# A change to a kernel

A Trainium2 kernel in Tile for eight cores. Each change is traced through the code before it is run; then its result is given, and at the end why.

## The inputs

From the reference program:

~~~python
D_MODEL = 2048
BATCH = 1
SEQ = 256
DEPTH = 2
HEAD_DIM = 128
Q_BLOCK = 128
GRID_W = 64
ROPE_THETA = 10000.0
NORM_EPS = 1e-6
NEG_INF = -1e30
A_HEADS = 8
DILATED_BRANCHES = ((128, 1), (512, 4), (2048, 16))
B_Q_HEADS = 8
B_KV_HEADS = 2
B_GROUP = B_Q_HEADS // B_KV_HEADS
C_HEADS = 16
C_Q_RANK = 512
C_KV_RANK = 512
C_NOPE_DIM = 128
C_ROPE_DIM = 64
C_V_DIM = 128
D_FF = 5632
CONV_WIDTH = 3
A_QKV_COLS = 3 * A_HEADS * HEAD_DIM
B_Q_COLS = B_Q_HEADS * HEAD_DIM
B_KV_COLS = B_KV_HEADS * HEAD_DIM
IN0_COLS = A_QKV_COLS + B_Q_COLS + 2 * B_KV_COLS
MIX0_WIDTH = (A_HEADS + B_Q_HEADS) * HEAD_DIM
IN1_COLS = C_Q_RANK + C_KV_RANK + C_ROPE_DIM
MIX1_WIDTH = C_HEADS * C_V_DIM
kernel_name = 'hybrid_dilated_gqa_mla_convglu_encoder'
~~~

The reference program's inputs, by name, type and shape, before any split over the cores:

~~~text
x: bfloat16 [1, 256, 2048]
l0_mix_pre: bfloat16 [2048]
l0_w_in: bfloat16 [2048, 4608]
l0_q_norm: bfloat16 [128]
l0_k_norm: bfloat16 [128]
l0_w_out: bfloat16 [2048, 2048]
l0_mix_post: bfloat16 [2048]
l0_ffn_pre: bfloat16 [2048]
l0_w_up: bfloat16 [2048, 11264]
l0_conv_w: bfloat16 [3, 5632]
l0_conv_b: bfloat16 [5632]
l0_w_down: bfloat16 [5632, 2048]
l0_ffn_post: bfloat16 [2048]
l1_mix_pre: bfloat16 [2048]
l1_w_in: bfloat16 [2048, 1088]
l1_q_a_norm: bfloat16 [512]
l1_kv_a_norm: bfloat16 [512]
l1_w_uq: bfloat16 [512, 3072]
l1_w_ukv: bfloat16 [512, 4096]
l1_w_out: bfloat16 [2048, 2048]
l1_mix_post: bfloat16 [2048]
l1_ffn_pre: bfloat16 [2048]
l1_w_up: bfloat16 [2048, 11264]
l1_conv_w: bfloat16 [3, 5632]
l1_conv_b: bfloat16 [5632]
l1_w_down: bfloat16 [5632, 2048]
l1_ffn_post: bfloat16 [2048]
~~~

## The kernel

This version passes the check below. Parts that the changes do not touch are left out, as marked.

~~~python
import numpy as np
import concourse.bass as bass
import concourse.tile as tile
from concourse import mybir
BF = mybir.dt.bfloat16
F16 = mybir.dt.float16
F32 = mybir.dt.float32
AF = mybir.ActivationFunctionType
ALU = mybir.AluOpType
AX = mybir.AxisListType
GROUPS = [list(range(8))]
ALL8 = ("core_a", "core_b", "hbm")
EPS = 1e-6
D = 2048
NC16 = 16
FF = 704
ACT_SCALE = 1.0 / 16.0
# ... lines 18 to 33 left out
def _tables():
    pos = np.arange(256)
    ca, sa = _rope_np(pos, 128)
# ... lines 37 to 54 left out
    fold = np.zeros((128, 128), np.float32)
    for k in range(128):
        fold[k, k % 64] = 1.0
        fold[k, 64 + k % 64] = 1.0
    f = lambda a: np.ascontiguousarray(a.astype(np.float32))
    return dict(ropea=f(ra), ropeb=f(rb), logc=f(logc), ropeq=f(ropeq), ropek=f(ropek), ident=f(np.concatenate([ident, fold], 1)))
def kernel(tc, ins, outs):
# ... lines 62 to 67 left out
    with es:
        wp = es.enter_context(tc.sbuf_pool(name="wp", bufs=1))
        cp = es.enter_context(tc.sbuf_pool(name="cp", bufs=1))
        ap_ = es.enter_context(tc.sbuf_pool(name="act", bufs=1))
        tp = es.enter_context(tc.sbuf_pool(name="tmp", bufs=2))
        pp = es.enter_context(tc.psum_pool(name="pp", bufs=1))
        def big(shape, dt=F32, name="pbig"):
            return pp.tile(shape, dt, tag="big", bufs=6, name=name)
        def warm(n):
            if n:
                t = big([128, 512], name="warm")
                for _ in range(n):
                    nc.tensor.matmul(t[:], wsrc[:, 0:128], wsrc[:], start=True, stop=True)
        flip = [0]
        def small(shape, dt=F32, name="psml"):
            flip[0] ^= 1
# ... lines 84 to 94 stand in the diff
        def gate(d, target):
            if target is not None:
                tc.add_manual_dep(d.ins, target.ins.name, SYNC)
            return d
        def exchange(dst, src, **kw):
            dst, src = dst[:], src[:]
            s = cc.sems[next(semi)]
            n = cc.remote_dma_broadcast_einops(dst, src, remote_sem=s, **kw)
            cc.wait_inc(s, n, acquire=[dst])
        def a2a(h, k, st):
            s = cc.sems[next(semi)]
            n = cc.remote_dma_broadcast_einops(rsb[h][k][:], snd[h][k][:], remote_sem=s, rearrange="R p S c t -> S p R c t")
            cc.wait_inc(s, n, acquire=[rsb[h][k][:]])
        bg = []
        def tick():
            for e in list(bg):
                e[1] -= 1
                if e[1] <= 0:
                    try:
                        e[1] = next(e[0])
                    except StopIteration:
                        bg.remove(e)
        def spawn(g, wait=1):
            bg.append([g, wait])
        def run(*gens):
            for g in gens:
                next(g, None)
        nc.scalar.preload_act_table_set("natural_log_exp_and_others")
        idf = cp.tile([128, 256], F32, name="idf")
        nc.scalar.dma_start(out=idf[:], in_=dr["ident"][:, :])
        gp0r = cp.tile([16, 128], BF, name="gp0r")
        nc.scalar.dma_start(out=gp0r[:], in_=ins["l0_mix_pre"][:].rearrange("(c p) -> c p", p=128))
        gvr = cp.tile([128, 128], BF, name="gvr")
        vecs = ["l0_mix_pre", "l0_mix_post", "l0_ffn_pre", "l0_ffn_post", "l1_mix_pre", "l1_mix_post", "l1_ffn_pre", "l1_ffn_post"]
        x_in = ins["x"][0]
        xt = wp.tile([128, 2, 2048], BF, tag="s0", name="xt")
        for cg in range(4):
# ... lines 132 to 137 left out
        for kg in range(4):
# ... lines 139 to 152 left out
        wo0 = wp.tile([128, 2, 2048], BF, tag="wo", name="wo0")
        wor = ins["l0_w_out"].rearrange("(s r) d -> r s d", s=2)
        nc.sync.dma_start(out=wo0[:], in_=wor[bass.ds(pid * 128, 128), :, :])
        def load_up_kg(L, kg, g=None, g2=None):
            w = ins[f"l{L}_w_up"]
            t = wp.tile([128, 4, 2 * FF], BF, tag="wup", bufs=4, name=f"wup{L}")
            rows = w[kg * 512 : kg * 512 + 512, :].rearrange("(c p) d -> p c d", p=128)
            parts = [((0, 640), (64, 640)), ((640, 704), (0, 64)), ((704, 1408), (5632, FF))]
            def go(which, gt):
                for i in which:
                    (a, e), (o, n) = parts[i]
                    gate(nc.sync.dma_start(out=t[:, :, a:e], in_=rows[:, :, bass.ds(pid * FF + o, n)]), gt)
            return t, go
        def load_down(L, g=None):
            w = ins[f"l{L}_w_down"]
            ts = []
            for j in range(3):
                t = wp.tile([128, 2, 2048], BF, tag=f"s{j}", name=f"wd{L}{j}")
                if j == 0:
                    nc.gpsimd.memset(t[64:128, 0, :], 0.0)
                    gate(nc.sync.dma_start(out=t[0:64, 0, :], in_=w[0:64, :]), g)
                    gate(nc.sync.dma_start(out=t[:, 1, :], in_=w[64:192, :]), g)
                else:
                    r0 = 64 + 128 * (2 * j - 1)
                    gate(nc.sync.dma_start(out=t[:], in_=w[r0 : r0 + 256, :].rearrange("(c p) d -> p c d", p=128)), g)
                ts.append(t)
            return ts
        junk_t = wp.tile([128, 2, 2048], BF, tag="wup", bufs=4, name="junk")
        wup0 = []
        for kg in range(3):
            t, go = load_up_kg(0, kg)
            go((0, 1, 2), None)
            wup0.append(t)
# ... lines 186 to 192 stand in the diff
        nc.gpsimd.tensor_scalar(gqkf[:, 0, :], gqk[:, 0, :], 128.0 ** -0.5, None, ALU.mult)
        nc.gpsimd.tensor_copy(gqkf[:, 1, :], gqk[:, 1, :])
        csg = cp.tile([128, 12, 128], F32, tag="u6", name="csg")
        cosg = csg[:, 0:4, :].rearrange("p (a b) d -> p a b d", a=2)
        sing = csg[:, 4:8, :].rearrange("p (a b) d -> p a b d", a=2)
        for tb in range(2):
            for i in range(2):
                nc.gpsimd.tensor_tensor(cosg[:, tb, i, :], ropeb[tb][:, 0, :], gqkf[:, i, :], ALU.mult)
                for s in range(2):
                    v4 = lambda a: a.rearrange("p (g s d) -> p g s d", g=2, s=2)
                    nc.gpsimd.tensor_tensor(
                        v4(sing[:, tb, i, :])[:, :, s, :], v4(ropeb[tb][:, 1, :])[:, :, s, :],
                        v4(gqkf[:, i, :])[:, :, 1 - s, :], ALU.mult)
        for v, nm in enumerate(vecs):
            nc.gpsimd.dma_start(out=gvr[16 * v : 16 * v + 16, :], in_=ins[nm][:].rearrange("(c p) -> c p", p=128))
        pvr = cp.tile([56, 128], BF, name="pvr")
        nc.gpsimd.memset(pvr[:], 0.0)
        for L in range(2):
            cw, cb = ins[f"l{L}_conv_w"], ins[f"l{L}_conv_b"]
# ... lines 212 to 214 left out
            nc.gpsimd.dma_start(out=pvr[r + 15 : r + 20, :], in_=cb[64:704].rearrange("(j p) -> j p", p=128))
            nc.gpsimd.dma_start(out=pvr[r + 20 : r + 23, 0:64], in_=cw[:, 0:64])
            nc.gpsimd.dma_start(out=pvr[r + 23 : r + 24, 0:64], in_=cb[0:64].rearrange("(j p) -> j p", p=64))
        for i, nm in enumerate(["l1_q_a_norm", "l1_kv_a_norm"]):
            nc.gpsimd.dma_start(out=pvr[48 + 4 * i : 52 + 4 * i, :], in_=ins[nm][:].rearrange("(c p) -> c p", p=128))
        idb = cp.tile([128, 128], BF, name="idb")
        nc.vector.tensor_copy(idb[:], idf[:, 0:128])
        idh = cp.tile([128, 256], F16, name="idh")
        nc.vector.tensor_copy(idh[:], idf[:])
        fold = idh[:, 128:256]
        ones = cp.tile([128, 128], BF, name="ones")
        nc.vector.memset(ones[:], 1.0)
        wsrc = cp.tile([128, 512], BF, name="wsrc")
# ... lines 228 to 232 left out
        epsq = cp.tile([128, 1], F32, name="epsq")
        nc.vector.memset(epsq[:], EPS * EPS)
        wx = cp.tile([128, 128], BF, name="wx")
        nc.vector.memset(wx[:], EPS * 512 / (256 * D))
        eps256 = cp.tile([128, 1], F32, name="eps256")
# ... lines 238 to 262 left out
        def hi_mm(c, which):
            w = win0[c // 4][:, c % 4, :, :]
            for tb in range(2):
                hi = xhi[:, c, tb * 128 : tb * 128 + 128]
                for k in which:
                    t, ws = {"B": (pB, w[:, 3:5, :]), "A": (pA, w[:, 0:2, :]), "V": (pV, w[:, 2:6:3, :])}[k]
                    nc.tensor.matmul(t[tb][:], hi, ws, start=(c == 0), stop=(c == 15 and k != "B"))
        ssx = cp.tile([128, 2], F32, name="ssx")
        r0 = cp.tile([128, 2], F32, name="r0")
        lnx = cp.tile([128, 2], F32, name="lnx")
        junk = junk_t
        for cg in range(4):
            xpose(cg)
        for cg in range(4):
            for hf in range(2):
                cs2 = range(4 * cg + 2 * hf, 4 * cg + 2 * hf + 2)
# ... lines 279 to 282 left out
                for c in cs2:
                    hi_mm(c, "A")
                for c in cs2:
                    hi_mm(c, "V")
        warm(7)
        for tb in range(2):
            nc.scalar.activation(junk[:, tb, :], xt[:, tb, :], AF.Square, accum_out=ssx[:, tb : tb + 1])
        nc.scalar.activation(lnx[:], ssx[:], AF.Ln, bias=epst[:], scale=1.0 / D)
        nc.scalar.activation(r0[:], lnx[:], AF.Exp, scale=-0.5)
        for tb in range(2):
            r = r0[:, tb : tb + 1]
            nc.vector.tensor_scalar(cosg[:, tb, :, :], cosg[:, tb, :, :], r, None, ALU.mult)
            nc.vector.tensor_scalar(sing[:, tb, :, :], sing[:, tb, :, :], r, None, ALU.mult)
        qkaT = ap_.tile([128, 2, 256], F16, tag="q1", name="qkaT")
        qkbT = ap_.tile([128, 2, 256], F32, tag="q2", name="qkbT")
        v0 = ap_.tile([128, 2, 2, 128], F16, tag="q3", name="v0")
        def swapped(t, w):
            n = 128 // w
# ... lines 301 to 307 stand in the diff
            t1, t2 = fa("t1a"), fa("t2a")
            nc.gpsimd.tensor_tensor(t1[:], qa[:], ropea[:, tb, 0, None, :].to_broadcast([128, 2, 128]), ALU.mult)
            nc.gpsimd.tensor_tensor(
                t2[:].rearrange("p i (s d) -> p i s d", s=2), swapped(qa, 64),
                ropea[:, tb, 1, :].rearrange("p (s d) -> p s d", s=2)[:, None, :, :].to_broadcast([128, 2, 2, 64]), ALU.mult)
            ra = tp.tile([128, 2, 128], F16, name="ra")
            nc.gpsimd.tensor_tensor(ra[:], t1[:], t2[:], ALU.add)
            yield
            pta = small([128, 2, 128], F16, name="pta")
            for i in range(2):
                nc.tensor.transpose(pta[:, i, :], ra[:, i, :], idh[:, 0:128])
            nc.scalar.copy(qkaT[:, :, tb * 128 : tb * 128 + 128], pta[:])
            yield
        def post_b_ssq(tb, ssq):
            r = r0[:, tb : tb + 1]
            for i in range(2):
                jk = tp.tile([128, 128], BF, name="jk")
                nc.scalar.activation(jk[:], pB[tb][:, i, :], AF.Square, scale=r, accum_out=ssq[:, i : i + 1])
            lq = tp.tile([128, 2], F32, name="lq0")
            nc.scalar.activation(lq[:], ssq[:], AF.Ln, bias=epst[:], scale=1.0 / 128)
            nc.scalar.activation(ssq[:], lq[:], AF.Exp, scale=-0.5)
        def post_b_rope(tb, tt):
            t4 = tp.tile([128, 2, 128], F32, tag="fb", bufs=5, name="t4")
            nc.vector.tensor_tensor(tt[:], pB[tb][:], cosg[:, tb, :, :], ALU.mult)
            nc.vector.tensor_tensor(
                t4[:].rearrange("p i (g s d) -> p (i g) s d", g=2, s=2), swapped(pB[tb], 32),
                sing[:, tb, :, :].rearrange("p i (g s d) -> p (i g) s d", g=2, s=2), ALU.mult)
            nc.vector.tensor_tensor(tt[:], tt[:], t4[:], ALU.add)
        def post_b_end(tb, tt, rq):
            rb = tp.tile([128, 2, 128], F32, tag="fb", bufs=5, name="rb")
            nc.scalar.activation(rb[:, 0, :], tt[:, 0, :], AF.Copy, scale=rq[:, 0:1])
            nc.vector.tensor_scalar(rb[:, 1, :], tt[:, 1, :], rq[:, 1:2], None, ALU.mult)
            yield
# ... lines 341 to 345 left out
        def attn(score, vget, oT, sl, sc=1.0, mask=None):
            ps = big([128, 256], name="ps")
            score(ps)
            if mask is not None:
                s = tp.tile([128, 256], F32, tag="fb", bufs=5, name="smask")
                nc.vector.scalar_tensor_tensor(s[:], ps[:], sc, mask, ALU.mult, ALU.add)
                src = s
            else:
                src = ps
            nm = tp.tile([128, 1], F32, tag="nm", bufs=4, name="nm")
            nc.vector.tensor_reduce(nm[:], src[:], AX.X, ALU.max, negate=True)
            p = tp.tile([128, 256], F16, tag="p", bufs=4, name="p")
            den = tp.tile([128, 1], F32, tag="den", bufs=4, name="den")
            nc.scalar.activation(p[:], src[:], AF.Exp, bias=nm[:], accum_out=den[:])
            yield
            nc.vector.reciprocal(den[:], den[:])
            nc.vector.tensor_scalar(p[:], p[:], den[:], None, ALU.mult)
            yield
            pt = big([128, 2, 128], F16, name="ptp")
            for kb in range(2):
                nc.tensor.transpose(pt[:, kb, :], p[:, kb * 128 : kb * 128 + 128], idh[:, 0:128])
            pts = tp.tile([128, 2, 128], F16, tag="pts", bufs=2, name="pts")
            nc.scalar.copy(pts[:], pt[:])
            yield
# ... lines 370 to 372 left out
            nc.vector.tensor_copy(oT[:, sl], po[:])
            yield
        snd = [[cp.tile([128, 8, 8, 16], F16, name=f"snd{h}{k}") for k in range(2)] for h in range(2)]
        def out_proj(h, kws, alloc, extra=None):
            st = {}
            c = 0
            for b, nb in enumerate((4, 4, 4, 2, 2)):
                po = alloc([128, nb, 128], name="pout")
                for ci in range(nb):
                    for i, (w, a) in enumerate(kws):
                        nc.tensor.matmul(po[:, ci, :], w[:, (c + ci) * 128 : (c + ci) * 128 + 128], a, start=(i == 0), stop=(i == len(kws) - 1))
                    if ci % 2 == 1:
                        tick()
# ... lines 386 to 400 stand in the diff
            per = chunks // ngrp
            for g in range(ngrp):
                for c in range(per):
                    last = c == per - 1 and (g == ngrp - 1 or not opened)
# ... lines 405 to 454 stand in the diff
        def ffn(L, wup, wd, outer_c, late, hook, between):
            bk = [[big([128, 4, 128], name="pu") for _ in range(3)] for h in range(2)]
            order = [("m", 5, 640)] + [("g", j, 128 * j) for j in range(5)] + [("v", j, 768 + 128 * j) for j in range(5)]
            def dst(h, n):
                return bk[h][n // 4][:, n % 4, :]
            def mm(h, n, c, st, sp):
                o = order[n][2]
                w = wup[c // 4][:, c % 4, o : o + 128]
                return nc.tensor.matmul(dst(h, n), w, agb[h][:, :, c, :], start=st, stop=sp)
            def up(h, n):
                for c in range(16):
# ... lines 466 to 477 stand in the diff
            def ids(h, js):
                for j in js:
                    nc.scalar.activation(t_of(h, j), gate_of(h, j), AF.Identity, bias=par(3, j), scale=par(1, j))
            def stts(h, js):
                for j in js:
                    g, t = gate_of(h, j), t_of(h, j)
                    nc.vector.scalar_tensor_tensor(t[:, 1:128], g[:, 0:127], par(0, j), t[:, 1:128], ALU.mult, ALU.add)
                    nc.vector.scalar_tensor_tensor(t[:, 0:127], g[:, 1:128], par(2, j), t[:, 0:127], ALU.mult, ALU.add)
# ... lines 486 to 488 left out
            def edge(h, js):
                for j in js:
                    t = t_of(h, j)
                    if h == 0:
                        nc.vector.scalar_tensor_tensor(t[:, 127:128], gate_of(1, j)[:, 0:1], par(2, j), t[:, 127:128], ALU.mult, ALU.add)
                    else:
                        nc.vector.scalar_tensor_tensor(t[:, 0:1], gate_of(0, j)[:, 127:128], par(0, j), t[:, 0:1], ALU.mult, ALU.add)
            def gelu(h, js):
                for j in js:
                    nc.scalar.activation(t_of(h, j), t_of(h, j), AF.Gelu)
# ... lines 499 to 505 stand in the diff
                sl = slice(h * 128, h * 128 + 128)
                return [(wd[0][:, 0, :], actm[:, sl])] + [(wd[(j + 1) // 2][:, (j + 1) % 2, :], acts[j][:, sl]) for j in range(5)]
            if outer_c:
                for i, t in enumerate(bk[0]):
                    e = 3 if i == 2 else 4
                    nc.tensor.matmul(t[:, 0:e, :], zrow[0:1, 0:128], zrow[0:1, 0 : 128 * e], start=True, stop=False)
                for kg in range(4):
                    for n in range(11):
                        for c in range(4 * kg, 4 * kg + 4):
# ... lines 515 to 517 left out
                        if kg == 0 and n == 0:
                            late(m)
                    if kg == 1:
                        hook(m)
            else:
                for n in range(11):
                    m = up(0, n)
                    tick()
                    if n == 2:
                        hook(m)
# ... lines 528 to 547 stand in the diff
            def extra(b):
                if b == 0:
                    taps(1, (1, 2))
                elif b == 1:
                    edge(1, (5, 0, 1, 2))
                elif b == 2:
                    gelu(1, (5, 0, 1, 2))
                    ids(1, (3, 4))
                elif b == 3:
# ... lines 557 to 574 stand in the diff
        def blk_gains():
            pgv = small([128, 128], BF, name="pgv")
            nc.tensor.transpose(pgv[:], gvr[:], idb[:])
# ... lines 578 to 584 stand in the diff
            for h in range(2):
                nc.scalar.copy(xres[h][:], pxs[:, :, 16 * h : 16 * h + 16])
        def blk_par():
            ppv = small([128, 56], BF, name="ppv")
            nc.tensor.transpose(ppv[:], pvr[:], idb[0:56, 0:56])
            nc.vector.tensor_copy(pvT[:], ppv[:])
            nc.vector.tensor_scalar(pvT[:, 48:56], pvT[:, 48:56], 16.0, None, ALU.mult)
        def unit0(i, qb):
            sl = slice(qb * 128, qb * 128 + 128)
            src = (qkaT, qkbT)[i]
            def score(ps):
                nc.tensor.matmul(ps[:], src[:, 0, sl], src[:, 1, :], start=True, stop=True)
# ... lines 597 to 602 stand in the diff
        post_b_ssq(1, rqs[1])
        post_b_rope(0, tts[0])
        run(pa[0])
        post_b_ssq(0, rqs[0])
        post_b_rope(1, tts[1])
        run(pa[1])
        pe_ = [post_b_end(0, tts[0], rqs[0]), post_b_end(1, tts[1], rqs[1])]
        run(pe_[0], pe_[1], pe_[0], pe_[1])
        run(pa[0])
        run(b0)
        warm(1)
        run(pa[1])
        warm(1)
        nc.scalar.activation(v0[:, 0, :, :], pV[0][:], AF.Copy, scale=r0[:, 0:1])
        run(a0, b0)
        nc.vector.tensor_scalar(v0[:, 1, :, :], pV[1][:], r0[:, 1:2], None, ALU.mult)
        run(a1, a0, b1)
        warm(2)
        run(b0)
        warm(3)
        run(a0)
        warm(2)
        run(a1, b0, b1, a0)
        warm(2)
# ... lines 627 to 643 stand in the diff
        t, go03 = load_up_kg(0, 3)
        wup0.append(t)
        wd0, win1 = [], []
        ropeq = cp.tile([128, 2, 256], F32, tag="lr", name="ropeq")
        ropek = cp.tile([128, 2, 16], F32, name="ropek")
        wuq = wp.tile([128, 4, 384], BF, tag="wuq", name="wuq")
        wuqr = wp.tile([128, 4, 256], BF, name="wuqr")
        wukv = wp.tile([128, 4, 2, 2, 128], BF, name="wukv")
        wo1 = wp.tile([128, 2, 2048], BF, tag="wo", name="wo1")
        def late_up0(g):
            go03((1, 0, 2), g)
        def load_in1(kg, g=None):
            t = wp.tile([128, 4, 1152], BF, tag="win", bufs=4, name="win1")
            rows = ins["l1_w_in"][kg * 512 : kg * 512 + 512, :].rearrange("(c p) d -> p c d", p=128)
# ... lines 658 to 660 left out
            win1.append(t)
        def load_rest(g):
# ... lines 663 to 665 left out
            wd0.extend(load_down(0, g))
            for kg in range(4):
                load_in1(kg)
            load_qkv1(None)
        def load_qkv1(g):
            gate(nc.sync.dma_start(out=wuq[:], in_=ins["l1_w_uq"].rearrange("(c p) d -> p c d", p=128)), g)
            for h in range(2):
                for dst, src, n in ((64 * h, 128, 64), (128 + 64 * h, 160, 32), (160 + 64 * h, 128, 32)):
                    nc.gpsimd.tensor_copy(wuqr[:, :, dst : dst + n], wuq[:, :, 192 * h + src : 192 * h + src + n])
            gate(nc.sync.dma_start(out=wukv[:], in_=ins["l1_w_ukv"].rearrange("(c p) (h s d) -> p c h s d", p=128, h=2, s=2)), g)
# ... lines 676 to 735 stand in the diff
        kn1 = [qk1[:, 2 + i, :] for i in range(2)]
        qr1t = ap_.tile([128, 2, 256], F16, tag="q3", name="qr1")
        qr1 = [qr1t[:, i, :] for i in range(2)]
        kr1 = ap_.tile([128, 256], F16, name="kr1")
        v1 = ap_.tile([128, 2, 2, 128], F16, tag="q1", name="v1")
# ... lines 741 to 751 stand in the diff
                    nc.tensor.matmul(pk[:, i, :], wukv[:, c, i, 0, :], A[:, :, 4 + c, :], start=(c == 0), stop=(c == 3))
            nc.scalar.copy(kn1[0][:, sl], pk[:, 0, :])
            return nc.vector.tensor_copy(kn1[1][:, sl], pk[:, 1, :])
        def v_part(h):
            pv = big([128, 2, 128], name="pvn")
            for c in range(4):
                nc.tensor.matmul(pv[:], ckv[h][:, c, :], wukv[:, c, :, 1, :], start=(c == 0), stop=(c == 3))
            nc.scalar.copy(v1[:, h, :, :], pv[:])
        def q_part(h):
            sl = slice(h * 128, h * 128 + 128)
            A = acb[h]
            pq = big([128, 4, 128], name="pq")
            for i, (w, o) in enumerate(((wuq, 0), (wuq, 192), (wuqr, 0), (wuqr, 128))):
                for c in range(4):
                    nc.tensor.matmul(pq[:, i, :], w[:, c, o : o + 128], A[:, :, c, :], start=(c == 0), stop=(c == 3))
            for i in range(2):
                nc.scalar.mul(qn1[i][:, sl], pq[:, i, :], s192)
            ta = tp.tile([128, 128], F32, name="ta")
            tb_ = tp.tile([128, 128], F32, name="tb_")
            nc.vector.tensor_tensor(ta[:], pq[:, 2, :], ropeq[:, 0, sl], ALU.mult)
            nc.vector.tensor_tensor(tb_[:], pq[:, 3, :], ropeq[:, 1, sl], ALU.mult)
            for i in range(2):
                ps_ = slice(64 * i, 64 * i + 64)
                nc.vector.tensor_tensor(qr1[i][ps_, sl], ta[ps_, :], tb_[ps_, :], ALU.add)
        oT1 = [ap_.tile([128, 256], F16, tag=f"oT{i}", name=f"oT1{i}") for i in range(2)]
        def unit1(i, qb):
            sl = slice(qb * 128, qb * 128 + 128)
            def score(ps):
# ... lines 780 to 810 stand in the diff
            xb = tp.tile([128, 2, 16, 8], BF, name="xb")
            nc.vector.tensor_copy(xb[:], xres[h][:].rearrange("p (j e) t -> p e t j", e=2))
            yield
            pf = small([128, 2, 128], BF, name="pf")
            for e in range(2):
                nc.tensor.transpose(pf[:, e, :], xb[:, e, :, :].rearrange("p t j -> p (t j)"), idb[:])
            nc.scalar.copy(fs[h][:].rearrange("p (e d) -> p e d", e=2), pf[:])
            fin = agb[h][:].rearrange("p r c t -> p r (c t)")
            exchange(fin, fs[h][:].bitcast(F16), repeat="R p f -> S p R f")
            dst = bass.AP(tensor=out.tensor, offset=out.offset + h * 128 * 2048, ap=[[256, 128], [16 * 2048, 8], [1, 256]])
            nc.sync.dma_start(out=dst, in_=fin.bitcast(BF))
            yield
        def tail(h):
            for _ in chain(h, 7, None, UN, None):
                yield 1
# ... lines 826 to 832 stand in the diff
        run(fin0, fin0)
        for _ in tail(1):
            pass
~~~

## The check

Each version is built for the chip and then run in the instruction-level simulator with its race detector on. The run must end, and the outputs must be finite and agree with the reference within bounds. A version can fail by a data race, a semaphore race, a deadlock, NaN or inf, wrong values, a read of memory that it has not written, or a refusal by the build. The simulator fills memory that was never written with NaN and refuses most reads of bytes that still belong to an earlier tile. Tile gives a tile its slot at its first write; tiles of one tag take their slots in the order in which the code first writes them, while other ready work may be reordered; a deadlock over slots is found when the kernel is built. The race detector takes semaphore waits and drains, with what follows from them, as order. Queue order serves between TensorE's matmuls and transposes, except in the row-tile case below; on another engine it does not order a compute instruction's write after an earlier compute instruction's read, whatever the distance. It also counts as data races, when nothing orders them, two engines on one PSUM bank and 32-partition quadrant, reads included; two matmuls from different row tiles of one tiling mode into one bank and quadrant; and two Pool instructions in which different Q7 cores both read or both write the same 16 partitions, the cores being counted from each operand's start partition. A wait on an engine's compute instruction covers its earlier compute instructions. Most reads of SBUF or PSUM bytes last written under another tensor's name are refused, padding included.

## Change 1, to the kernel above

~~~diff
--- before.py
+++ after.py
@@ -84,11 +84,12 @@
             return pp.tile(shape, dt, tag=("m", "ssq")[flip[0]], bufs=1, name=name)
         rsb = [[cp.tile([128, 8, 8, 16], F16, name=f"rsb{h}{k}") for k in range(2)] for h in range(2)]
         agb = [cp.tile([128, 8, 16, 16], F16, name=f"agb{h}") for h in range(2)]
+        r2b = [cp.tile([128, 8, 16], F32, name=f"r2b{h}") for h in range(2)]
         acb = [cp.tile([128, 8, 9, 16], F16, name=f"acb{h}") for h in range(2)]
         cc = es.enter_context(
-            tc.collective(replica_groups=GROUPS, shared_outs=[t[:] for t in rsb[0] + rsb[1] + agb + acb], sems=24)
+            tc.collective(replica_groups=GROUPS, shared_outs=[t[:] for t in rsb[0] + rsb[1] + agb + acb + r2b], sems=28)
         )
-        semi = iter(range(24))
+        semi = iter(range(28))
         ENG = mybir.EngineType
         es.enter_context(tc.manual_schedule(engines={ENG.PE, ENG.Activation, ENG.DVE, ENG.SP}))
         SYNC = mybir.DependencyInfo(mybir.DependencyClass.Sync, mybir.DependencyReason.DATA)
@@ -186,7 +187,7 @@
         gqk = cp.tile([128, 2, 128], BF, name="gqk")
         nc.gpsimd.dma_start(out=gqk[:, 0, :], in_=ins["l0_q_norm"][None, :].to_broadcast([128, 128]))
         nc.gpsimd.dma_start(out=gqk[:, 1, :], in_=ins["l0_k_norm"][None, :].to_broadcast([128, 128]))
-        ropeb = [tp.tile([128, 2, 128], F32, tag="fa", bufs=8, name="ropeb") for _ in range(2)]
+        ropeb = [tp.tile([128, 2, 128], F32, tag="fa", bufs=6, name="ropeb") for _ in range(2)]
         for tb in range(2):
             nc.gpsimd.dma_start(out=ropeb[tb][:], in_=dr["ropeb"][:, tb, :, :])
         gqkf = cp.tile([128, 2, 128], F32, name="gqkf")
@@ -301,7 +302,7 @@
             v = t[:].rearrange("p i (g s d) -> p (i g) s d", s=2, d=w)
             return bass.AP(tensor=v.tensor, offset=v.offset + w, ap=[v.ap[0], [2 * w, n], [-w, 2], [1, w]])
         def fa(name):
-            return tp.tile([128, 2, 128], F32, tag="fa", bufs=8, name=name)
+            return tp.tile([128, 2, 128], F32, tag="fa", bufs=6, name=name)
         def post_a(tb):
             qa = fa("qa")
             nc.scalar.activation(qa[:], pA[tb][:], AF.Copy, scale=r0[:, tb : tb + 1])
@@ -386,15 +387,16 @@
                 o = snd[h][c // 8][:, :, c % 8 : c % 8 + nb, :].rearrange("p r c t -> p c r t")
                 i_ = po[:].rearrange("p c (r t) -> p c r t", r=8)
                 if b % 2 == 0:
-                    nc.scalar.copy(o, i_)
+                    last = nc.scalar.copy(o, i_)
                 else:
-                    nc.vector.tensor_copy(o, i_)
+                    last = nc.vector.tensor_copy(o, i_)
                 c += nb
                 if extra is not None:
                     extra(b)
                 if b in (1, 4):
                     a2a(h, c // 8 - 1, st)
-        def rnorm(sq, chunks, scale, ngrp=1, eps=None, ps=None):
+            return last
+        def rnorm(sq, chunks, scale, ngrp=1, eps=None, ps=None, r=None):
             opened = ps is not None
             if not opened:
                 ps = pp.tile([128, ngrp, 16], F32, tag="ssq", bufs=1, name="pssq")
@@ -405,50 +407,62 @@
                     nc.tensor.matmul(ps[:, g, :], ones[:], sq[:, g * per + c, :], start=(c == 0 and not opened), stop=last)
             ln = tp.tile([128, ngrp, 16], F32, name=f"ln{ngrp}")
             nc.scalar.activation(ln[:], ps[:], AF.Ln, bias=(eps or epst)[:], scale=scale)
-            r = tp.tile([128, ngrp, 16], F32, name=f"r{ngrp}")
+            if r is None:
+                r = tp.tile([128, ngrp, 16], F32, name=f"r{ngrp}")
             nc.scalar.activation(r[:], ln[:], AF.Exp, scale=-0.5)
             return r
-        def bc_c(v):
-            return gT[:, v, :, None].to_broadcast([128, 16, 16])
+        def bc_c(v, t=None):
+            return (gT if t is None else t)[:, v, :, None].to_broadcast([128, 16, 16])
         def bc_t(r):
             return r.to_broadcast([128, 16, 16])
         sqm = {}
         lsq = {}
-        def chain(h, vpost, vpre, unit, hout, done=None, u=1, late=None):
+        hsi = {}
+        late = [cp.tile([128, 1, 16], F32, name=f"late{h}") for h in range(2)]
+        def chain(h, vpost, vpre, unit, hout, done=None, fin=None, u=1):
             pm = pp.tile([128, 16, 16], F32, tag="m", bufs=1, name="pm")
-            for k in range(2):
+            def total(k):
                 for s in range(8):
                     nc.tensor.matmul(pm[:, 8 * k : 8 * k + 8, :], idh[:, 0:128], rsb[h][k][:, s, :, :], start=(s == 0), stop=(s == 7))
+            f16 = lambda nm: tp.tile([128, 16, 16], F32, tag="fb", bufs=5, name=nm)
+            total(0)
+            if vpre is not None:
+                xg = f16("xg")
+                nc.vector.tensor_tensor(xg[:], xres[h][:], bc_c(vpre), ALU.mult)
+            yield u
+            total(1)
             sq = tp.tile([128, 16, 16], BF, name="sq")
             sqm[h] = nc.scalar.activation(sq[:], pm[:], AF.Square)
-            mg = tp.tile([128, 16, 16], F32, tag="fb", bufs=5, name="mg")
+            if vpre is not None:
+                mgg = f16("mgg")
+                nc.vector.tensor_tensor(mgg[:], pm[:], bc_c(vpost - 1, gpp), ALU.mult)
+            mg = f16("mg")
             nc.vector.tensor_tensor(mg[:], pm[:], bc_c(vpost), ALU.mult)
             yield u
             r = rnorm(sq, 16, unit / D)
+            if vpre is not None:
+                nc.vector.tensor_tensor(mgg[:], mgg[:], bc_t(r[:]), ALU.mult)
+                hsi[h] = nc.vector.tensor_tensor(hout[:], xg[:], mgg[:], ALU.add)
+                if done is not None:
+                    done(h)
+                yield u
             nc.vector.tensor_tensor(mg[:], mg[:], bc_t(r[:]), ALU.mult)
             nc.vector.tensor_tensor(xres[h][:], xres[h][:], mg[:], ALU.add)
             if vpre is not None:
-                if late is not None:
-                    yield u
                 sq2 = tp.tile([128, 16, 16], BF, name="sq2")
                 nc.scalar.activation(sq2[:], xres[h][:], AF.Square)
-                xg = hout if late is not None else tp.tile([128, 16, 16], F32, tag="fb", bufs=5, name="xg")
-                nc.vector.tensor_tensor(xg[:], xres[h][:], bc_c(vpre), ALU.mult)
-                if late is not None:
-                    lsq[h] = tp.tile([128, 16], BF, name="lsq")
-                    with nc.allow_low_precision("sum of squares"):
-                        nc.vector.tensor_reduce(lsq[h][:], sq2[:].rearrange("p c t -> p t c"), AX.X, ALU.add)
-                yield 2 * u
-                if late is None:
-                    r2 = rnorm(sq2, 16, 1.0 / D)
-                    nc.vector.tensor_tensor(hout[:], xg[:], bc_t(r2[:]), ALU.mult)
-                else:
-                    late[h] = rnorm(lsq[h][:, None, :], 1, 1.0 / (256 * D), eps=eps256)
-            if done is not None:
-                done(h)
+                lsq[h] = tp.tile([128, 16], BF, name="lsq")
+                with nc.allow_low_precision("sum of squares"):
+                    nc.vector.tensor_reduce(lsq[h][:], sq2[:].rearrange("p c t -> p t c"), AX.X, ALU.add)
+                yield u
+                rnorm(lsq[h][:, None, :], 1, 1.0 / (256 * D), eps=eps256, r=late[h])
+                if fin is not None:
+                    fin(h)
         hs = [cp.tile([128, 16, 16], F16, name=f"hs{h}") for h in range(2)]
         def ag(h):
             exchange(agb[h], hs[h], repeat="R p c t -> S p R c t")
+        def ex_r2(h):
+            exchange(r2b[h], late[h][:, 0, :], repeat="R p t -> S p R t")
         actm = ap_.tile([128, 256], F16, name="actm")
         nc.gpsimd.memset(actm[64:128, :], 0.0)
         acts = [ap_.tile([128, 256], F16, name=f"act{j}") for j in range(5)]
@@ -466,12 +480,21 @@
                     last = mm(h, n, c, c == 0, c == 15)
                 return last
             gall = cp.tile([128, 6, 256], F32, tag="u6", name="gall")
+            gsb = [ap_.tile([128, 6, 128], F16, tag=f"q{2 - h}", name="gsb") for h in range(2)]
+            def r2(h, n):
+                return r2b[h][:].rearrange("p r t -> p (r t)")[:, None, :].to_broadcast([128, n, 128])
+            def norm(h, k):
+                a, n = ((0, 4), (4, 2))[k]
+                nc.vector.tensor_tensor(gsb[h][:, a : a + n, :], bk[h][k][:, 0:n, :], r2(h, n), ALU.mult)
+            def scl(h, a, e):
+                v = gall[:, a:e, 128 * h : 128 * h + 128]
+                nc.vector.tensor_tensor(v, v, r2(h, e - a), ALU.mult)
             def par(k, j):
                 np_ = 64 if j == 5 else 128
                 o = L * 24 + (20 + k if j == 5 else 5 * k + j)
                 return pvT[0:np_, o : o + 1]
             def gate_of(h, j):
-                return dst(h, 0)[0:64, :] if j == 5 else dst(h, j + 1)
+                return gsb[h][0:64, 0, :] if j == 5 else gsb[h][:, j + 1, :]
             def t_of(h, j):
                 a = 128 * h
                 return gall[0 : 64 if j == 5 else 128, j, a : a + 128]
@@ -499,7 +522,7 @@
             def act(j, h):
                 sl = slice(128 * h, 128 * h + 128)
                 if j == 5:
-                    nc.vector.scalar_tensor_tensor(actm[0:64, sl], dst(h, 0)[64:128, :], ACT_SCALE, t_of(h, 5), ALU.mult, ALU.mult)
+                    nc.vector.scalar_tensor_tensor(actm[0:64, sl], gsb[h][64:128, 0, :], ACT_SCALE, t_of(h, 5), ALU.mult, ALU.mult)
                 else:
                     nc.vector.scalar_tensor_tensor(acts[j][:, sl], dst(h, 6 + j), ACT_SCALE, t_of(h, j), ALU.mult, ALU.mult)
             def kws(h):
@@ -528,20 +551,26 @@
             while bg:
                 tick()
             nc.scalar.preload_act_table_set("gelu_and_others")
+            norm(0, 0)
+            norm(0, 1)
             taps(0, (5, 0, 1, 2))
             taps(0, (3, 4))
             for n in range(4):
                 up(1, n)
+            norm(1, 0)
             edge(0, (5, 0, 1, 2))
             gelu(0, (5, 0, 1, 2))
             act(5, 0)
+            scl(0, 0, 3)
             for j in range(3):
                 act(j, 0)
             taps(1, (5, 0))
             for n in range(4, 8):
                 up(1, n)
+            norm(1, 1)
             edge(0, (3, 4))
             gelu(0, (3, 4))
+            scl(0, 3, 5)
             act(3, 0)
             act(4, 0)
             up(1, 8)
@@ -557,18 +586,21 @@
                     stts(1, (3, 4))
                     edge(1, (3, 4))
                     act(5, 1)
+                    scl(1, 0, 3)
                     act(0, 1)
             out_proj(0, kws(0), small, extra)
             gelu(1, (3, 4))
             act(1, 1)
+            scl(1, 3, 5)
             nc.scalar.preload_act_table_set("natural_log_exp_and_others")
             up(1, 9)
             up(1, 10)
             for j in range(2, 5):
                 act(j, 1)
             between()
-            out_proj(1, kws(1), big)
+            return out_proj(1, kws(1), big)
         gT = cp.tile([128, 8, 16], F32, name="gT")
+        gpp = cp.tile([128, 6, 16], F32, name="gpp")
         pvT = cp.tile([128, 56], F32, name="pvT")
         xres = [cp.tile([128, 16, 16], F32, name=f"xres{h}") for h in range(2)]
         oT0 = [ap_.tile([128, 256], F16, tag=f"oT{i}", name=f"oT{i}") for i in range(2)]
@@ -578,7 +610,9 @@
             nc.vector.tensor_copy(gT[:], pgv[:].rearrange("p (v c) -> p v c", v=8))
             for v in (3, 7):
                 nc.vector.tensor_scalar(gT[:, v, :], gT[:, v, :], 1.0 / ACT_SCALE, None, ALU.mult)
-            nc.vector.tensor_scalar(gT[:, 4, :], gT[:, 4, :], 1.0 / 16, None, ALU.mult)
+            for v in (2, 4, 6):
+                nc.vector.tensor_scalar(gT[:, v, :], gT[:, v, :], 1.0 / 16, None, ALU.mult)
+            nc.vector.tensor_tensor(gpp[:, 0:6:2, :], gT[:, 1:7:2, :], gT[:, 2:8:2, :], ALU.mult)
             pxs = small([128, 16, 32], BF, name="pxs")
             for c in range(16):
                 nc.tensor.transpose(pxs[:, c, :], xsr[:, c * 128 : c * 128 + 128], idb[0:32, 0:32])
@@ -597,6 +631,8 @@
             if i == 0:
                 return attn(score, lambda kb: v0[:, kb, 0, :], oT0[0], sl, 128.0 ** -0.5, mask=logc[:, qb, :])
             return attn(score, lambda kb: v0[:, kb, 1, :], oT0[1], sl)
+        def with_chain(ca):
+            return lambda b: run(ca) if b < 3 else None
         a0, b0, a1, b1 = unit0(0, 0), unit0(1, 0), unit0(0, 1), unit0(1, 1)
         pa = [post_a(0), post_a(1)]
         tts, rqs = [fa("tt0"), fa("tt1")], [tp.tile([128, 2], F32, name="rq0") for _ in range(2)]
@@ -627,17 +663,12 @@
         out_proj(0, [(wo0[:, i, :], oT0[i][:, 0:128]) for i in range(2)], big)
         run(a1, b1, a1, b1)
         blk_gains()
-        cA, cB = chain(0, 1, 2, 1.0, hs[0], ag, 2), chain(1, 1, 2, 1.0, hs[1], ag)
-        spawn(cA, 3)
-        out_proj(1, [(wo0[:, i, :], oT0[i][:, 128:256]) for i in range(2)], big)
+        cA, cB = chain(0, 1, 2, 1.0, hs[0], ag, ex_r2), chain(1, 1, 2, 1.0, hs[1], ag, ex_r2)
+        out_proj(1, [(wo0[:, i, :], oT0[i][:, 128:256]) for i in range(2)], big, with_chain(cA))
         def pair(ca, cb):
-            bg.clear()
             run(ca)
-            warm(2)
+            warm(6)
             run(ca)
-            warm(1)
-            run(cb)
-            warm(3)
             spawn(cb, 1)
         pair(cA, cB)
         blk_par()
@@ -676,60 +707,61 @@
         def load_out1(g):
             gate(nc.sync.dma_start(out=wo1[:], in_=ins["l1_w_out"].rearrange("(h p) d -> p h d", p=128)), g)
         cs = [cp.tile([128, 9, 16], F16, name=f"cs{h}") for h in range(2)]
-        def c_proj(h):
-            pc = big([128, 9, 16], name="pc")
-            def floor():
-                ps = big([128, 2, 16], name="pssc")
-                nc.tensor.matmul(ps[:], wx[:], lsq[h][:, None, :].to_broadcast([128, 2, 16]), start=True, stop=False)
-                return ps
-            def gemm(n0, n1):
-                for n in range(n0, n1):
-                    for c in range(16):
-                        nc.tensor.matmul(pc[:, n, :], win1[c // 4][:, c % 4, n * 128 : n * 128 + 128], hs[h][:, c, :], start=(c == 0), stop=(c == 15))
-            gemm(0, 6)
-            yield
-            gemm(6, 8)
-            yield
-            ps = floor()
-            gemm(8, 9)
-            sq = tp.tile([128, 8, 16], BF, name="sqc")
-            nc.scalar.activation(sq[:], pc[:, 0:8, :], AF.Square)
-            yield
+        pcs, sqcs, khs, cgs = {}, {}, {}, {}
+        def c_gemm(h, n0, n1):
+            if n0 == 0:
+                pcs[h] = big([128, 9, 16], name="pc")
+            for n in range(n0, n1):
+                for c in range(16):
+                    nc.tensor.matmul(pcs[h][:, n, :], win1[c // 4][:, c % 4, n * 128 : n * 128 + 128], hs[h][:, c, :], start=(c == 0), stop=(c == 15))
+        def c_pre(h):
+            pc = pcs[h]
+            sqcs[h] = tp.tile([128, 8, 16], BF, name="sqc")
+            nc.scalar.activation(sqcs[h][:], pc[:, 0:8, :], AF.Square)
             kt = tp.tile([128, 16], F32, name="kt")
             nc.vector.tensor_tensor(kt[:], pc[:, 8, :], ropek[:, h, :], ALU.mult)
-            kh = tp.tile([128, 16], F16, name="kh")
-            nc.vector.tensor_tensor(kh[:], kt[:], late[h][:, 0, :], ALU.mult)
-            cg = tp.tile([128, 8, 16], F32, tag="fb", bufs=5, name="cg")
-            nc.vector.tensor_tensor(cg[:], pc[:, 0:8, :], pvT[:, 48:56, None].to_broadcast([128, 8, 16]), ALU.mult)
-            r = rnorm(sq, 8, 0.5, ngrp=2, eps=epsq, ps=ps)
-            pk = pp.tile([128, 16], F32, tag="m", bufs=1, name="pk")
-            nc.tensor.matmul(pk[:], fold, kh[:], start=True, stop=True)
+            khs[h] = tp.tile([128, 16], F16, name="kh")
+            nc.vector.tensor_tensor(khs[h][:], kt[:], late[h][:, 0, :], ALU.mult)
+            cgs[h] = tp.tile([128, 8, 16], F32, tag="fb", bufs=5, name="cg")
+            nc.vector.tensor_tensor(cgs[h][:], pc[:, 0:8, :], pvT[:, 48:56, None].to_broadcast([128, 8, 16]), ALU.mult)
+        def c_end(h):
+            ps = big([128, 2, 16], name="pssc")
+            nc.tensor.matmul(ps[:], wx[:], lsq[h][:, None, :].to_broadcast([128, 2, 16]), start=True, stop=False)
+            r = rnorm(sqcs[h], 8, 0.5, ngrp=2, eps=epsq, ps=ps)
+            pk = big([128, 16], name="pk")
+            nc.tensor.matmul(pk[:], fold, khs[h][:], start=True, stop=True)
             nc.scalar.copy(cs[h][:, 8, :], pk[:])
-            nc.vector.tensor_tensor(
-                cs[h][:, 0:8, :].rearrange("p (g c) t -> p g c t", g=2), cg[:].rearrange("p (g c) t -> p g c t", g=2),
+            i = nc.vector.tensor_tensor(
+                cs[h][:, 0:8, :].rearrange("p (g c) t -> p g c t", g=2), cgs[h][:].rearrange("p (g c) t -> p g c t", g=2),
                 r[:, :, None, :].to_broadcast([128, 2, 4, 16]), ALU.mult)
             exchange(acb[h], cs[h], repeat="R p c t -> S p R c t")
-            yield
+            return i
         UN = 1.0 / (ACT_SCALE * ACT_SCALE)
-        late = {}
-        ch = [chain(0, 3, 4, UN, hs[0], late=late), chain(1, 3, 4, UN, hs[1], late=late)]
-        cpj = [c_proj(0), c_proj(1)]
-        ffn(0, wup0, wd0, True, late_up0, load_rest, lambda: spawn(ch[0], 5))
+        ch = [chain(0, 3, 4, UN, hs[0]), chain(1, 3, 4, UN, hs[1])]
+        late_copy = ffn(0, wup0, wd0, True, late_up0, load_rest, lambda: spawn(ch[0], 5))
         while bg:
             tick()
+        run(ch[1])
         load_out1(sqm[0])
-        run(cpj[0], ch[1], cpj[0], ch[1], cpj[0], ch[1], cpj[0], cpj[1])
-        wup1 = []
+        wup1, gos = [], []
         for kg in range(3):
             t, go = load_up_kg(1, kg)
             wup1.append(t)
-            if kg == 0:
-                go((0, 1, 2), sqm[1])
-            elif kg == 1:
-                go1 = go
-            else:
-                go2 = go
-        run(cpj[1], ch[1], cpj[1])
+            gos.append(go)
+        gos[0]((2, 1, 0), late_copy)
+        gos[1]((2,), late_copy)
+        c_gemm(0, 0, 7)
+        run(ch[1])
+        c_gemm(0, 7, 9)
+        c_pre(0)
+        run(ch[1])
+        ga = c_end(0)
+        gos[1]((1, 0), ga)
+        gos[2]((2,), ga)
+        warm(2)
+        c_gemm(1, 0, 4)
+        run(ch[1], ch[1])
+        c_gemm(1, 4, 9)
         s192 = 192.0 ** -0.5
         qk1 = ap_.tile([128, 4, 256], F16, tag="q2", name="qk1")
         qn1 = [qk1[:, i, :] for i in range(2)]
@@ -741,11 +773,14 @@
         nc.gpsimd.memset(qr1[0][64:128, :], 0.0)
         nc.gpsimd.memset(qr1[1][0:64, :], 0.0)
         ckv = [tp.tile([128, 4, 128], F16, name="ckv") for h in range(2)]
-        def k_part(h):
+        def k_copy(h):
             sl = slice(h * 128, h * 128 + 128)
             A = acb[h]
             nc.vector.tensor_copy(kr1[:, sl].rearrange("p (r t) -> p r t", r=8), A[:, :, 8, :])
             nc.vector.tensor_copy(ckv[h][:].rearrange("p c (r t) -> p c r t", r=8), A[:, :, 4:8, :].rearrange("p r c t -> p c r t"))
+        def k_part(h):
+            sl = slice(h * 128, h * 128 + 128)
+            A = acb[h]
             pk = big([128, 2, 128], name="pkn")
             for i in range(2):
                 for c in range(4):
@@ -780,31 +815,33 @@
                 nc.tensor.matmul(ps[:], qn1[i][:, sl], kn1[i], start=True, stop=False)
                 nc.tensor.matmul(ps[:], qr1[i][:, sl], kr1[:], start=False, stop=True)
             return attn(score, lambda kb: v1[:, kb, i, :], oT1[i], sl)
-        gk = k_part(0)
-        run(cpj[1])
+        k_copy(0)
+        c_pre(1)
+        gb = c_end(1)
+        t, go3 = load_up_kg(1, 3)
+        wup1.append(t)
+        gos[2]((1, 0), gb)
+        go3((2, 1, 0), gb)
+        k_part(0)
         q_part(0)
-        go1((0, 1, 2), gk)
-        go2((1, 0), gk)
+        v_part(0)
+        k_copy(1)
         k_part(1)
         a0, b0, a1, b1 = unit1(0, 0), unit1(1, 0), unit1(0, 1), unit1(1, 1)
         run(a0, b0)
-        v_part(0)
         v_part(1)
+        q_part(1)
         run(a0, b0, a0, b0)
+        run(a1, b1)
         run(a0, b0)
-        q_part(1)
         out_proj(0, [(wo1[:, i, :], oT1[i][:, 0:128]) for i in range(2)], big, lambda b: run(a1, b1) if b < 2 else None)
-        run(a1, b1, a1, b1)
-        cA, cB = chain(0, 5, 6, 1.0, hs[0], ag, 2), chain(1, 5, 6, 1.0, hs[1], ag)
-        spawn(cA, 3)
-        out_proj(1, [(wo1[:, i, :], oT1[i][:, 128:256]) for i in range(2)], big)
+        run(a1, b1)
+        cA, cB = chain(0, 5, 6, 1.0, hs[0], ag, ex_r2), chain(1, 5, 6, 1.0, hs[1], ag, ex_r2)
+        out_proj(1, [(wo1[:, i, :], oT1[i][:, 128:256]) for i in range(2)], big, with_chain(cA))
         pair(cA, cB)
-        t, go3 = load_up_kg(1, 3)
-        wup1.append(t)
         wd1 = []
         def late_up1(g):
-            go2((2,), g)
-            go3((1, 0, 2), None)
+            pass
         fs = [cp.tile([128, 256], BF, name=f"fs{h}") for h in range(2)]
         out = outs[0][0]
         def final(h):
@@ -826,7 +863,7 @@
             for _ in final(h):
                 pass
         tl0 = chain(0, 7, None, UN, None)
-        ffn(1, wup1, wd1, True, late_up1, lambda m: wd1.extend(load_down(1, m)), lambda: spawn(tl0, 2))
+        ffn(1, wup1, wd1, True, late_up1, lambda m: wd1.extend(load_down(1, hsi[1])), lambda: spawn(tl0, 2))
         while bg:
             tick()
         fin0 = final(0)
~~~

### Trace

1. Hunks, in order.
 - `r2b` added to the collective's shared outs; semaphores 24 to 28.
 - Tag "fa" falls from 8 to 6 slots.
 - `out_proj` returns its last copy; `rnorm` takes an output `r`.
 - `chain` is rewritten: `total(k)`, `xg`, `mgg`, `late[h]`, `lsq[h]`, new `fin`; `ex_r2` sends `late[h]`.
 - `ffn`: new F16 `gsb` (tags q2, q1), `norm`, `scl`; `gate_of` and `act(5, h)` now read `gsb`.
 - `gpp` added; gT rows 2, 4, 6 scaled by 1/16.
 - `with_chain`, `pair`, the order of layer 1's projections, weight gates and `load_down` gate change.

2. Semaphores: do 28 suffice? `out_proj` runs 8 times with 2 `a2a` each, so 16. `ag` runs for 2 halves in 2 layers, so 4. `exchange(acb[h], ...)` gives 2 and `final` 2, so 24. `ex_r2` adds 4. The total is exactly 28, each taken once by `next(semi)`.

3. Chain stepping. With `vpre` set there are four yields: after `total(0)`, after `mg`, after `done`, after `lsq`; a fifth advance ends with `fin(h)`. `with_chain(cA)` advances for b = 0, 1, 2, which reaches `ag`; `pair` runs it twice more, reaching `ex_r2`. For `ch[1]` the printed advances are one after the FFN, one after `c_gemm(0, 0, 7)`, one after `c_pre(0)`, then two. `c_gemm(1, 0, 4)` stands after the third, when `hs[1]` is written. `c_end(1)` stands after the fifth, so `lsq[1]` and `late[1]` exist. The order is consistent.

4. Values. gpp rows 0, 2, 4 hold gT1·gT2, gT3·gT4, gT5·gT6, and `vpost - 1` is 0, 2, 4. Thus `hout` is (x + m·r·gpost)·gpre, with the 1/16 in both terms. `late` is rsqrt(sum/(256D) + eps256), sixteen times the plain norm, so r2 undoes the 1/16. The gate is multiplied by r2 in `norm`. For j = 0..4 the value still comes raw from PSUM, and `scl` multiplies the gelu output by r2 over [0,3) and [3,5). Slot 5 is left out of `scl` because its value half lies in `gsb`, already normalised. Each value gets r2 once.

5. Is `gsb` written before it is read? `norm(h, 0)` writes n = 0..3 from `bk[h][0]`, and `norm(h, 1)` writes n = 4, 5 from `bk[h][1]`, all 128 partitions. `taps(0, ...)` follows both. `edge(0, (5, 0, 1, 2))` reads half 1 at n = 0..3 after `norm(1, 0)`; `edge(0, (3, 4))` follows `norm(1, 1)`. `up(1, 4..7)` fills the bank that `norm(1, 1)` reads before it. No unwritten byte is read.

6. Slots. Tag q2 is taken in turn by `qkbT` (2048 bytes), `gsb[0]` (1536), `qk1` (2048) and layer 1's `gsb[0]`; q1 by `qkaT`, `gsb[1]`, `v1` and `gsb[1]`. q1 grows by 512 bytes, and "fa" gives back 2 KiB. Each occupant's last reader precedes the next first write in program order, so no slot cycle appears. `pk` moves to a "big" bank beside `pc` and `pssc`, within six.

7. Operand legality of the moved reads. The conv `scalar_tensor_tensor` calls now have `gsb` as in0, `gall` as in1 and `par` as pointer scalar; for j = 5 all are partitions 0:64, starting at 0, and for other j all 128. These agree.
 `act` for j = 5 reads `nc.vector.scalar_tensor_tensor(actm[0:64, sl], gsb[h][64:128, 0, :], ACT_SCALE, t_of(h, 5), ALU.mult, ALU.mult)`. In0 starts at partition 64, in quadrant 2. In1 is `gall[0 : 64 if j == 5 else 128, j, a : a + 128]`, which starts at partition 0, in quadrant 0.
 In the old line in0 was `dst(h, 0)[64:128, :]`, a PSUM tile, so only one input lay in SBUF. Now both tensor inputs lie in SBUF.

8. Is that difference allowed? The Trainium skill's page "VectorE: DVE Perf Modes" states that the compiler back end compares the start partitions of the SBUF inputs of `scalar_tensor_tensor`, among others, and refuses the instruction with NCC_IBIR297 when they differ. Here 64 and 0 differ. Tile guards later DVE instructions against the hang such an instruction can cause, but that wait orders execution and leaves the operands unequal. The immediate scalar adds no third start, and the output starting at 0 is not part of the comparison. The fault is static: it stands in `act(5, 0)` and `act(5, 1)`, in both layers.

9. Other new operands. `norm` reads PSUM bank data and `r2b`, one PSUM input and one SBUF input from partition 0. `scl` takes `gall` and `r2b`, both from partition 0. `mgg` takes `pm` and `gpp`, then SBUF tiles from partition 0. The `gpp` product uses two stepped slices of `gT`, all from partition 0. `kt`, `khs` and `cgs` keep their starts. None repeats the mismatch.

10. Sharing of `r2b` between layers. `exchange` waits with `acquire=[dst]` before `norm` reads it, and later FFN and mix `a2a` rounds separate the second sending from the first layer's readers. `late[h]`, the send source, is rewritten only by the next chain's `rnorm`, which Tile orders behind its readers.
 The new weight gates name `late_copy`, `ga`, `gb` and `hsi[1]`, all earlier instructions in program order, and show no cycle.

11. Ranking. Steps 2 to 6 and 10 close, so the dataflow appears sound. The one fault followed to its end is step 7's operand pair, which is met on every schedule at build time, before any simulated run. The remaining doubt is whether the build used here applies that back-end comparison. The forecast is a refusal by the build at `act(5, h)`.

Verdict before the run: the build refuses it (chance of passing: 13 in 100).

### Result

The version passed the check.

## Why change 1 passed

A near version was refused by the build:

~~~text
ValueError: Not enough space for pool "tmp" with 26.375 kb per partition, max_allocated=0 in MemoryType.SB. There was 19.1875 kb per partition left
Pool allocated at kernel.py:84
~~~

From that version to this one:

~~~diff
--- before.py
+++ after.py
@@ -188,5 +188,5 @@
         nc.gpsimd.dma_start(out=gqk[:, 0, :], in_=ins["l0_q_norm"][None, :].to_broadcast([128, 128]))
         nc.gpsimd.dma_start(out=gqk[:, 1, :], in_=ins["l0_k_norm"][None, :].to_broadcast([128, 128]))
-        ropeb = [tp.tile([128, 2, 128], F32, tag="fa", bufs=8, name="ropeb") for _ in range(2)]
+        ropeb = [tp.tile([128, 2, 128], F32, tag="fa", bufs=6, name="ropeb") for _ in range(2)]
         for tb in range(2):
             nc.gpsimd.dma_start(out=ropeb[tb][:], in_=dr["ropeb"][:, tb, :, :])
@@ -303,5 +303,5 @@
             return bass.AP(tensor=v.tensor, offset=v.offset + w, ap=[v.ap[0], [2 * w, n], [-w, 2], [1, w]])
         def fa(name):
-            return tp.tile([128, 2, 128], F32, tag="fa", bufs=8, name=name)
+            return tp.tile([128, 2, 128], F32, tag="fa", bufs=6, name=name)
         def post_a(tb):
             qa = fa("qa")
@@ -481,5 +481,5 @@
                 return last
             gall = cp.tile([128, 6, 256], F32, tag="u6", name="gall")
-            gsb = [cp.tile([128, 6, 128], F32, tag=f"gsb{h}", name="gsb") for h in range(2)]
+            gsb = [ap_.tile([128, 6, 128], F16, tag=f"q{2 - h}", name="gsb") for h in range(2)]
             def r2(h, n):
                 return r2b[h][:].rearrange("p r t -> p (r t)")[:, None, :].to_broadcast([128, n, 128])
~~~

The near version broke on space. The near version kept "fa" at 8 slots and put `gsb` in `cp` as two F32 tiles of [128, 6, 128], 3072 bytes each, 6 KiB per partition. Its build stopped with "Not enough space for pool "tmp" with 26.375 kb per partition", 19.1875 kb being left, so it was 7.1875 KiB short.

The lines that differ make up more than that. `tag="fa", bufs=6` drops two slots of 2 × 128 × 4 = 1024 bytes, 2 KiB. Moving `gsb` out of `cp` frees 6 KiB. As F16 it takes 1536 bytes: in q2 it fits under the 2048 bytes of `qkbT`, and in q1 it raises the slot from 1024 to 1536, 0.5 KiB. The net gain is 7.5 KiB, leaving 0.3125 KiB. That the pool must fit comes from the message; that a tag's slots are as large as its largest tile is how Tile sizes them.

Sharing q1 and q2 is safe because `qkaT`, `qkbT`, `qk1` and `v1` have their last readers before the next `gsb` is first written, and layer 0's `gsb` has its last readers before `qk1` and `v1` are. Six "fa" slots build as well.

The split start in `act(5, h)`, `gsb[h][64:128, 0, :]` against `t_of(h, 5)` at partition 0, did not stop this check.

The trace in hindsight. Step 8 went wrong. It quoted the skill's statement that the compiler back end refuses a `scalar_tensor_tensor` whose SBUF inputs start at different partitions, and took that as a refusal by this check's build. The check as printed builds each version for the chip and runs it in the instruction-level simulator, and nothing printed says that build runs that comparison. Tile makes the later Vector instructions that can hang with such an operand pair wait for it, which points to a build that accepts it; step 8 mentioned this and set it aside. Step 11 named the doubt, yet called the fault one that is met on every schedule and forecast the refusal from it.

Step 7's partition facts stand, and the passing version still has that mismatch in `act(5, 0)` and `act(5, 1)`. On the skill page's word the vendor's back end would refuse it; nothing printed shows that comparison run, and the simulator pass settles nothing about the chip.

Step 6 found no slot cycle but formed no total, though the 2 KiB given back and the 0.5 KiB growth were in its own numbers. Nothing there was false.

To carry over. When a tile takes the place of a PSUM operand, check start partitions, but tell a refusal that the skill page states from one that the build of the check is shown to make. When new tiles come with smaller pools, add up the bytes per tag.
